# A change to a kernel

A Trainium2 kernel in Tile. Each change is traced through the code before it is run; then its result is given, and at the end why.

## The inputs

From the reference program:

~~~python
D_MODEL = 2048
BATCH = 1
SEQ = 256
DEPTH = 1
N_META = 16
SB_HEADS = 8
SB_HEAD_DIM = D_MODEL // 16
SB_WIDTH = SB_HEADS * SB_HEAD_DIM
POOL_WINDOWS = (2, 4, 8, 16)
POOL_GROUPS = len(POOL_WINDOWS)
POOL_WIDTH = D_MODEL // 2
POOL_GROUP_DIM = POOL_WIDTH // POOL_GROUPS
Q_BLOCK = 128
RMS_EPS = 1e-6
IN_SIZES = (SB_WIDTH, SB_WIDTH, SB_WIDTH, SB_WIDTH, POOL_WIDTH, POOL_WIDTH, D_MODEL, D_MODEL)
IN_COLS = sum(IN_SIZES)
CHUNK = 64
RET_HEADS = 8
RET_DK = D_MODEL // 16
RET_DV = D_MODEL // RET_HEADS
GDN_HEADS = 16
GDN_DK = D_MODEL // GDN_HEADS
GDN_DV = D_MODEL // GDN_HEADS
CONV_K = 4
XATTN_HEADS = 4
XATTN_DH = D_MODEL // XATTN_HEADS
MEM_TOKENS = 256
D_FF = 4 * D_MODEL
ROPE_THETA = 10000.0
NORM_EPS = 1e-6
GDN_QKV = 2 * GDN_HEADS * GDN_DK + GDN_HEADS * GDN_DV
IN_SPLITS = (RET_HEADS * RET_DK, RET_HEADS * RET_DK, RET_HEADS * RET_DV, RET_HEADS * RET_DV,
             GDN_QKV, GDN_HEADS, GDN_HEADS, GDN_HEADS * GDN_DV, D_MODEL, D_MODEL)
def setup_inputs(seed=0):
    out = dict(first_inputs(seed))
    for name, value in second_inputs(seed + 1).items():
        if name != "x":
            out[name + "_2"] = value
    return out
def setup_inputs(seed=0):
    import zlib
    import numpy as np
    out = dict(_drawn_inputs(seed))
    spreads = {}
    factors = {'norm_gain': 4.155,
     'norm_mix_g_2': 3.348,
     'ret_gn_g_2': 8.0,
     'gdn_norm_g_2': 8.0,
     'norm_x_g_2': 8.0,
     'norm_mem_g_2': 8.0,
     'norm_ffn_g_2': 13.912,
     'norm_final_g_2': 7.729}
    for name, (base, spread) in spreads.items():
        noise = np.random.default_rng([zlib.crc32(name.encode()), seed]).standard_normal(out[name].shape)
        drawn = base * np.exp(spread * noise) if base else spread * noise
        out[name] = jnp.asarray(drawn.astype(out[name].dtype))
    for name, factor in factors.items():
        out[name] = (out[name] * factor).astype(out[name].dtype)
    return out
~~~

## The kernel

This version passes the check below. Parts that the changes do not touch are left out, as marked.

~~~python
import math
from collections import defaultdict
from contextlib import ExitStack
import numpy as np
import concourse.bass as bass
import concourse.tile as tile
from concourse import mybir
F32 = mybir.dt.float32
F32R = mybir.dt.float32r
I32 = mybir.dt.int32
AF = mybir.ActivationFunctionType
ALU = mybir.AluOpType
# ... lines 13 to 15 left out
P = 128
D = 2048
KB = 16
SEQ = 256
META = 16
# ... lines 21 to 27 stand in the diff
        self.kind, self.w, self.c0, self.ncols, self.kblks = kind, w, c0, ncols, kblks
        self.act, self.evac, self.tokens = act, evac, tokens
        self.kper = CH // ncols
        self.nch = kblks // self.kper
        self.ps = None
        self.late = 0
class Kern:
    def __init__(self, tc, a, ctx, dbg=None):
        self.tc, self.nc, self.a, self.dbg = tc, tc.nc, a, dbg
        nc = tc.nc
        self.V, self.S, self.G, self.T, self.Q, self.QS = nc.vector, nc.scalar, nc.gpsimd, nc.tensor, nc.sync, nc.sync
        self.sb = ctx.enter_context(tc.tile_pool(name="sb", bufs=1))
        self.pm = ctx.enter_context(tc.tile_pool(name="pm", bufs=4, space=PSUM))
# ... lines 41 to 60 stand in the diff
        return self.sb.tile([P, n], F32, tag="tiny" if n <= 8 else "tinyL", bufs=48 if n <= 8 else 4, name=self.nm(s))
    def bank(self):
        return self.pside.tile([P, 512], F32, tag="side", name=self.nm("side"))
    def tt(self, out, x, y, op, eng=None):
        (eng or self.V).tensor_tensor(out=out, in0=x, in1=y, op=op)
    def mul(self, out, x, y, eng=None):
        self.tt(out, x, y, ALU.mult, eng)
    def add(self, out, x, y, eng=None):
        self.tt(out, x, y, ALU.add, eng)
    def stt(self, out, x, s, y, op0, op1):
        self.V.scalar_tensor_tensor(out=out, in0=x, scalar=s, in1=y, op0=op0, op1=op1)
    def ts(self, out, x, s1, s2, op0, op1=None):
        if op1 is None:
# ... lines 74 to 76 left out
    def act(self, out, x, f, scale=1.0, bias=0.0, accum=None):
        if accum is None:
            self.S.activation(out, x, f, bias=bias, scale=scale)
        else:
            self.S.activation(out, x, f, bias=bias, scale=scale, accum_out=accum)
    def mm(self, out, l, r, start=True, stop=True):
        self.T.matmul(out, l, r, start=start, stop=stop)
    def tr(self, out, x, n):
        self.T.transpose(out, x, self.ident[:n, :n])
    def powm(self, out, x, n, e=None):
        self.tt(out, x, self.mhalf[: x.shape[0], :n], ALU.pow, self.G)
    def dump(self, name, ap):
# ... lines 89 to 95 stand in the diff
        if overlap and len(groups) >= 2:
            g0, g1 = groups[:2]
            groups = groups[2:]
            e0 = (g0.nch * 3) // 4
            e1 = (g1.nch * 3) // 4
            for g, lo, hi in ((g0, 0, e0), (g1, 0, e1), (g0, e0, g0.nch), (g1, e1, g1.nch)):
                seq += [(g, i) for i in range(lo, hi)]
        for g in groups:
            seq += [(g, i) for i in range(g.nch)]
        return seq
    def load(self, ch):
        g, i = ch[:2]
        raw = self.sb.tile([P, CH], F32, tag="raw", bufs=N_RAW, name=self.nm("raw"))
        k0 = i * g.kper
        src = g.w[k0 * P : (k0 + g.kper) * P, g.c0 : g.c0 + g.ncols].rearrange("(k p) n -> p k n", p=P)
        self.Q.dma_start(raw.rearrange("p (k n) -> p k n", k=g.kper), src)
        return raw
    def upper(self, raw):
        hi = self.sb.tile([P, CH], F32R, tag="whi", bufs=N_HI, name=self.nm("whi"))
        self.S.copy(hi, raw)
        return raw, hi
    def lower(self, raw, hi):
        lo = self.sb.tile([P, CH], F32R, tag="wlo", bufs=N_LO, name=self.nm("wlo"))
        self.tt(lo, raw, hi.bitcast(F32), ALU.subtract)
        return hi, lo
    def product(self, g, i, hi, lo):
        n = g.ncols
        if g.ps is None:
            nb = 2 if g.kind == "S" else n // P
            g.ps = [self.pm.tile([P, 512], F32, tag="main", name=self.nm("main")) for _ in range(nb)]
        t0, t1 = g.tokens
        for part in range(2):
            for kk in range(g.kper):
                k = i * g.kper + kk
                xh, xl = g.act(k)
                first, last = part == 0 and k == 0, part == 1 and k == g.kblks - 1
                if g.kind == "S":
                    wh, wl = hi[:, kk * n : (kk + 1) * n], lo[:, kk * n : (kk + 1) * n]
                    for tb in range(2):
                        s = slice(t0 + tb * P, t0 + (tb + 1) * P)
                        if part == 0:
                            self.mm(g.ps[tb], xh[:, s], wh, first, False)
# ... lines 138 to 140 left out
                else:
                    for b in range(n // P):
                        s = slice(kk * n + b * P, kk * n + (b + 1) * P)
                        o = g.ps[b][:, : t1 - t0]
                        if part == 0:
                            self.mm(o, hi[:, s], xh[:, t0:t1], first, False)
                            self.mm(o, hi[:, s], xl[:, t0:t1], False, False)
                        else:
                            self.mm(o, lo[:, s], xh[:, t0:t1], False, last)
    def lane(self, gen, parity):
        self.lanes.append([gen, parity])
    def advance(self, which=None):
        for ln in list(self.lanes):
            if which is None or ln[1] == which or ln[1] == 2:
# ... lines 155 to 158 left out
    def run(self, seq):
        n = len(seq)
        raws, his, parts = {}, {}, {}
        seen = [0, 0, 0]
        def ahead(kind, j):
            while seen[kind] <= min(j, n - 1):
                c = seen[kind]
                seen[kind] += 1
                if kind == 0:
                    raws[c] = self.load(seq[c])
                elif kind == 1:
                    his[c] = self.upper(raws.pop(c))
                else:
                    parts[c] = self.lower(*his.pop(c))
# ... lines 173 to 179 left out
        for i in range(n):
# ... lines 181 to 185 left out
            if done is not None:
                done.evac(done.ps)
                done = None
            g, ch = seq[i]
            self.product(g, ch, *parts.pop(i))
            if ch == g.nch - 1:
                if g.late:
# ... lines 193 to 206 stand in the diff
        nc, V, G, a = self.nc, self.V, self.G, self.a
        self.S.preload_act_table_set("exp_and_others")
        self.ident = self.c("ident", [P, P])
# ... lines 210 to 228 left out
    def gains(self):
        a, Q = self.a, self.Q
# ... lines 231 to 233 left out
        Q.dma_start(st0, a["norm_gain"][0].rearrange("(k p) -> k p", p=P))
        ps = self.bank()
        self.tr(ps[:, :16], st0, 16)
        self.V.tensor_copy(self.gT0, ps[:, :16])
        def rest():
            r = 0
            for n, rows in (("norm_mix_g_2", 16), ("norm_x_g_2", 16), ("norm_mem_g_2", 16), ("norm_ffn_g_2", 16),
                            ("pool_scale", 8)):
                Q.dma_start(st[r : r + rows, :], a[n][0].rearrange("(k p) -> k p", p=P))
                self.gcol[n] = r
                r += rows
            yield
            yield
            ps = self.bank()
            self.tr(ps[:, :72], st, 72)
            self.V.tensor_copy(self.gT, ps[:, :72])
            self.ts(self.gT[:, 64:72], self.gT[:, 64:72], 0.5, None, ALU.mult)
        return rest
# ... lines 252 to 254 left out
    def conv_weights(self):
        a, Q = self.a, self.Q
# ... lines 257 to 259 left out
        for i in range(2):
            Q.dma_start(sts[i], rows[i * 96 : (i + 1) * 96, :])
        yield
        yield
        ps = self.bank()
# ... lines 265 to 267 left out
    def rope_tables(self):
        a, Q, V = self.a, self.Q, self.V
        pi_ = self.A("posi", dt=I32)
        Q.dma_start(pi_, a["positions_2"][0:1, :].to_broadcast([P, SEQ]))
        rc = self.c("ropec", [P, 2])
        Q.dma_start(rc, a["rope_const"])
        ang = self.B("ang", SEQ)
        n1 = self.B("n1", SEQ)
# ... lines 276 to 279 left out
        for span in (1024.0, 1.0):
            c = 2.0 * math.pi * span
            self.ts(n1, ang, 1.0 / c, magic, ALU.mult, ALU.add)
            self.ts(n1, n1, magic, None, ALU.subtract)
            rest = c
            for _ in range(3):
                m, e = math.frexp(rest)
                part = math.ldexp(round(m * 4096.0) / 4096.0, e)
                rest -= part
                self.stt(ang, n1, -part, ang, ALU.mult, ALU.add)
# ... lines 290 to 297 stand in the diff
        self.act(self.cosT, n1, AF.Sin)
        self.ts(self.sinT, self.sinT, rc[:, 1:2], None, ALU.mult)
        self.dump("cosT", self.cosT)
        self.dump("sinT", self.sinT)
    def rstd(self, out, ss, n, scale=1.0 / D, eps=1e-6, p=P):
        t = self.tiny("rs", n)
        self.ts(t[:p], ss, scale, eps, ALU.mult, ALU.add)
        self.powm(out, t[:p], n)
    def sumcols(self, out, parts, p=P):
        self.V.tensor_reduce(out=out, in_=parts, axis=AX.X, op=ALU.add)
    def bcast(self, out, cols):
        dgs = []
        for col, p in cols:
            dg = self.A("dg", P)
            self.ts(dg[:p, :p], self.ident[:p, :p], col, None, ALU.mult)
            dgs.append((dg, p))
# ... lines 314 to 318 left out
                o += p
            self.V.tensor_copy(out, ps[:, :o])
        self.at(1, product)
# ... lines 322 to 327 stand in the diff
            for tb in range(2):
                self.tr(ps[:, tb * P : (tb + 1) * P], nat[tb][:, j * P : (j + 1) * P], P)
            mk = self.W if wide else self.A
            hi, lo = mk("thi", dt=F32R), mk("tlo", dt=F32R)
            s = scale if gain is None else self.gain(gain, k0 + j)
            self.split_from(ps[:, :SEQ], s, hi, lo)
            store[k0 + j] = (hi, lo)
    def block1(self):
        a, Q, V, S, T = self.a, self.Q, self.V, self.S, self.T
        x, meta = a["x"][0], a["meta_tokens"]
        self.xn = [[None] * 4, [None] * 4]
        self.ss = self.c("ss", [P, 12])
        self.hT = {}
        metas = []
        self.metas = []
        for c in range(4):
# ... lines 344 to 350 stand in the diff
        for tb in range(2):
            self.Q.dma_start(self.xn[tb][c], x[tb * P : (tb + 1) * P, sl])
        self.Q.dma_start(self.metas[c], meta[:, sl])
    def block1_turn(self, c):
        for j in range(4):
            k = c * 4 + j
            ps = self.bank()
            for tb in range(2):
                self.tr(ps[:, META + tb * P : META + (tb + 1) * P], self.xn[tb][c][:, j * P : (j + 1) * P], P)
            self.tr(ps[:, :META], self.metas[c][:, j * P : (j + 1) * P], META)
            hi, lo = self.A("hhi", 272, F32R), self.A("hlo", 272, F32R)
            self.split_from(ps[:, :272], self.gain("norm_gain", k), hi, lo)
            self.hT[k] = (hi, lo)
    def norm1(self, c):
        self.V.memset(self.ss, 0.0) if c == 0 else None
        jk = self.B("junk")
        self.act(jk[:META], self.metas[c], AF.Square, accum=self.ss[:META, 8 + c : 9 + c])
        jk = self.B("junk")
        self.act(jk, self.xn[0][c], AF.Square, accum=self.ss[:, c : c + 1])
        jk = self.B("junk")
        self.V.tensor_tensor_reduce(out=jk, in0=self.xn[1][c], in1=self.xn[1][c], op0=ALU.mult, op1=ALU.add,
                                    scale=1.0, scalar=0.0, accum_out=self.ss[:, 4 + c : 5 + c])
# ... lines 373 to 378 left out
        self.at(1, self.norm1b)
# ... lines 380 to 384 left out
    def groups1(self):
# ... lines 386 to 391 left out
        def gate(store, tag):
# ... lines 393 to 417 left out
        def evv(b0):
            def evac(ps):
# ... lines 420 to 424 left out
                def later():
                    for b in range(2):
                        pb = self.bank()
                        self.tr(pb[:META, :P], ts_[b][:, :META], P)
                        for j in range(2):
                            self.tr(pb[:, (j + 1) * P : (j + 2) * P], ts_[b][:, META + j * P : META + (j + 1) * P], P)
                        vn = self.B("vN")
                        S = self.S
                        S.copy(vn[:META, :P], pb[:META, :P])
                        S.copy(vn[:, P : 3 * P], pb[:, P : 3 * P])
                        self.vN[b0 + b] = vn
# ... lines 436 to 483 left out
        self.act(th, t, AF.Tanh, scale=0.5)
# ... lines 485 to 488 left out
    def attention(self, heads):
        for h in heads:
# ... lines 491 to 544 left out
            hi, lo = hl[:, 0:256], hl[:, 256:512]
# ... lines 546 to 549 left out
    def pooling(self):
# ... lines 551 to 553 left out
        for j in range(8):
# ... lines 555 to 564 left out
            while w < 2 ** (g + 1):
                t = self.A("win", 272)
                lo = 2 * w - 1
                self.add(t[:, lo:272], cur[:, lo:272], cur[:, lo - w : 272 - w], self.G)
# ... lines 569 to 572 left out
            self.stt(t, cur[:, META:272], 1.0 / w, u[:, META:272], ALU.mult, ALU.subtract)
            pooled[j] = t
            yield
        while len(self.sgp) < 8 or len(self.oA) < 8:
            yield
        sgp = {}
        for j in range(8):
            self.silu2(sgp, j, self.sgp.pop(j))
            if j % 2:
                yield
        while len(sgp) < 8:
            yield
        for g in range(4):
            for d in range(2):
# ... lines 587 to 591 left out
                self.stt(o, ps[:, :256], self.gain("pool_scale", j), sgp.pop(j), ALU.mult, ALU.mult)
                hi, lo = self.A("ohi", dt=F32R), self.A("olo", dt=F32R)
                self.S.copy(hi, o)
                self.tt(lo, o, hi.bitcast(F32), ALU.subtract)
                self.oP[j] = (hi, lo)
                yield
    def groups_out1(self):
        gs = []
        self.y = [[None] * 4, [None] * 4]
        self.h2T = {}
        self.ssa = self.c("ssa", [P, 16])
        w = self.a["w_out"][0]
        for g in range(4):
            def evac(ps, g=g):
                fg = self.B("fg")
                self.QS.dma_start(fg, self.a["final_gain"][g * 512 : (g + 1) * 512].unsqueeze(0).to_broadcast([P, 512]))
                nat = []
                self.yd = getattr(self, "yd", None) or [self.dr.tile([P, D], F32, tag=f"yd{tb}", name=f"yd{tb}") for tb in range(2)]
# ... lines 610 to 627 stand in the diff
            gs.append(Group("S", w, g * 512, 512, 16, lambda k: self.mT[k], evac))
        return gs
    def norm12(self):
        s = self.tiny("s", 4)
        self.sumcols(s, self.ssa.rearrange("p (a b) -> p a b", b=4))
# ... lines 633 to 635 left out
        def second():
            t = self.tiny("t")
            self.mul(t, self.rx1, self.rx1)
            self.mul(t, t, s[:, 2:4])
            self.rstd(r2, t, 2)
        self.at(1, second)
        self.at(2, lambda: self.norm12b(r2))
    def norm12b(self, r2):
        self.r12 = self.c("r12", [P, 2])
# ... lines 645 to 651 stand in the diff
        gab = self.A("gab", p=32)
        self.mul(gab, ps[0][:32, :SEQ], self.rB2[:32])
        z, l, th = self.A("gz", p=32), self.A("gl", p=32), self.A("gth", p=32)
        self.ts(z, gab, self.dtb, None, ALU.add)
        self.act(th, gab, AF.Tanh, scale=0.5)
# ... lines 657 to 660 left out
        self.act(l, l, AF.Exp, scale=-1.0)
# ... lines 662 to 665 left out
        def part2():
# ... lines 667 to 674 left out
            self.at(1, part3)
        def part3():
# ... lines 677 to 689 left out
            self.tt(self.egl, b[:, 32:48], self.gN[:, 0, :], ALU.subtract)
            self.act(self.egl, self.egl, AF.Exp)
            gr = self.A("gr", p=16)
            self.S.copy(gr, b[:16, P : 3 * P])
            self.grd = self.dr.tile([16, SEQ], F32, tag="grd", name="grd")
            self.QS.dma_start(self.grd, gr)
            self.flags.add("g")
        self.at(1, part2)
    def conv_silu(self, ps, blk, dst, key):
# ... lines 699 to 703 left out
        def scale():
# ... lines 705 to 720 left out
    def gdn_m(self, batch):
        V, G = self.V, self.G
# ... lines 723 to 727 left out
        def one(hh):
# ... lines 729 to 737 left out
            def s1():
# ... lines 739 to 741 left out
                for tb, s in enumerate(halves):
                    jk = self.A("jk", P)
                    V.tensor_tensor_reduce(out=jk, in0=ps[:, s], in1=self.ident, op0=ALU.mult, op1=ALU.add,
                                           scale=1.0, scalar=0.0, accum_out=kss[:, tb : tb + 1])
# ... lines 746 to 779 left out
        mb = [self.B("mb", p=64) for _ in range(2)]
# ... lines 781 to 789 left out
        for j in range(31):
            tj = v3(t[j // 16])[:, j % 16, 0 : j + 1]
            for o in range(2):
# ... lines 793 to 798 left out
                self.mul(w, v3(mb[o])[:, i0:16, j : j + 1].to_broadcast([64, m, j + 1]),
# ... lines 800 to 803 left out
        for o in range(2):
            self.QS.dma_start(rows(td, o), t[o])
            for o2 in range(2):
                self.S.copy(v3(mb[o])[:, :, 16 * o2 : 16 * o2 + 16],
# ... lines 808 to 810 left out
        for o in range(2):
            self.QS.dma_start(rows(xd, o), mb[o])
        yield
        self.flags.add(f"inv{batch}")
    def gdn(self, heads):
        V, G, S = self.V, self.G, self.S
        for h in heads:
            batch, hh = h // 8, h % 8
            while f"inv{batch}" not in self.flags or h not in self.gq or h not in self.gv:
                yield
            td, xd = self.td[batch], self.xd[batch]
            u = slice(2 * hh, 2 * hh + 2)
            x, t = self.W("X"), self.A("T", P)
# ... lines 824 to 828 left out
            self.QS.dma_start(gb, self.grd[h : h + 1, :].to_broadcast([P, SEQ]))
            for c in range(4):
                s = slice(32 * c, 32 * (c + 1))
                self.QS.dma_start(x3[s, :, s], xd[u, c].rearrange("u i j -> i u j"))
                if c < 3:
                    o = slice(32 * (c % 2), 32 * (c % 2) + 32)
                    self.QS.dma_start(t3[s, :, o], td[u, c].rearrange("u i j -> i u j"))
            yield
            k, q, v, m = self.gk.pop(h), self.gq.pop(h), self.gv.pop(h), self.gm.pop(h)
            dt, qs = self.A("dt"), self.A("qsq")
            for tb in range(2):
                s = slice(tb * P, (tb + 1) * P)
                self.act(dt[:, s], gb[:, s], AF.Relu, scale=-1.0, bias=self.gN[:, tb, h : h + 1])
            self.act(dt, dt, AF.Exp, scale=-1.0)
            self.act(qs, q, AF.Square)
            d3 = dt.rearrange("p (a b) -> p a b", a=2)
# ... lines 845 to 850 stand in the diff
                self.mm(b2[0:32, 384 + 32 * tb : 416 + 32 * tb], m3[32:64, tb, 0:32], x3[32:64, tb, 32:64])
                self.mm(b2[64:96, 384 + 32 * tb : 416 + 32 * tb], m3[96:128, tb, 64:96], x3[96:128, tb, 96:128])
            for tb in range(2):
                s = slice(tb * P, (tb + 1) * P)
                self.tr(b2[:, s], v[:, s], P)
            self.tr(b2[:, 256:384], k[:, 0:P], P)
            for tb in range(2):
                s = slice(tb * P, (tb + 1) * P)
                self.mm(b1[:, s], k[:, s], q[:, s])
            for tb in range(2):
                s = slice(tb * P, (tb + 1) * P)
# ... lines 862 to 865 left out
            rv, kd, at = self.A("rv"), self.A("kd", P), self.A("at")
            for tb in range(2):
                s = slice(tb * P, (tb + 1) * P)
                self.act(rv[:, s], b2[:, s], AF.Copy, scale=self.ha[:, h, tb : tb + 1])
            self.act(kd, b2[:, 256:384], AF.Copy, scale=self.egl[:, h : h + 1])
            self.mul(at, b1[:, 0:256], dt)
# ... lines 872 to 876 left out
            for tb in range(2):
                s, o = slice(32 * tb, 32 * tb + 32), slice(32 * tb, 32 * tb + 32)
# ... lines 879 to 883 left out
            S.copy(t3[32:64, :, 0:32], pv[32:64])
# ... lines 885 to 928 left out
            jk = self.A("jk")
# ... lines 930 to 948 left out
    def rope(self, ps, store, key):
        t, rot = self.A("rt"), self.A("rot")
        self.mul(t, ps[:, :SEQ], self.rB2)
# ... lines 952 to 954 left out
        def turn():
            self.mul(rot, rot, self.sinT, self.G)
            self.mul(t, t, self.cosT)
        def finish():
            self.add(t, t, rot)
            self.at(1, lambda: store.__setitem__(key, t))
        self.at(2, swap)
        self.at(5, turn)
        self.at(7, finish)
    def retention(self):
        V = self.V
        for h in range(8):
            while h not in self.rq or h not in self.rk or (0, h // 2) not in self.rv:
# ... lines 968 to 970 left out
            q, k = self.rq.pop(h), self.rk.pop(h)
# ... lines 972 to 976 left out
            self.mul(s[:, 0:256], b[:, 0:256], dt)
            self.mul(s[:, 256:384], b[:, 256:384], dt[:, 0:P])
            yield
            b = self.bank()
            c = slice((h % 2) * 256, (h % 2) * 256 + 256)
            rv0, rv1 = self.rv[(0, h // 2)], self.rv[(1, h // 2)]
# ... lines 983 to 987 left out
                V.bn_stats(out=st[:, tb * 6 : tb * 6 + 6], in_=b[:, tb * 256 : tb * 256 + 256])
                V.bn_aggr(out=mv[:, 2 * tb : 2 * tb + 2], in_=st[:, tb * 6 : tb * 6 + 6])
            self.rstd(rs, mv[:, 1:4:2], 2, 1.0, 1e-5)
# ... lines 991 to 998 stand in the diff
            yield
    def groups2(self):
        a = self.a
        w = a["w_in_2"][0]
        hact = lambda k: self.h2T[k]
        self.gk, self.gq, self.gv, self.gm = {}, {}, {}, {}
        self.rq, self.rk, self.rv = {}, {}, {}
        self.td, self.xd = {}, {}
        self.yg = [[None] * 4, [None] * 4]
        self.yr = [[None] * 4, [None] * 4]
# ... lines 1009 to 1013 left out
        def conv(store, base, h0):
            def evac(ps):
                for b in range(2):
                    self.conv_silu(ps[b], base // P + h0 + b, store, h0 + b)
            return evac
# ... lines 1019 to 1025 stand in the diff
        for batch in range(2):
            if batch:
                for g in range(4):
                    gs.append(Group("S", w, 2048 + g * 512, 512, 16, hact, evv(g)))
            for j in range(4):
                h = batch * 8 + 2 * j
                gs.append(Group("W", w, qkv + 2048 + h * P, 256, 16, hact, conv(self.gk, 2048, h)))
                if h == 2:
                    gs.append(Group("W", w, 12288, P, 16, hact, self.gdn_gates))
            for j in range(4):
                h = batch * 8 + 2 * j
                gs.append(Group("W", w, qkv + h * P, 256, 16, hact, conv(self.gq, 0, h)))
                gs.append(Group("W", w, qkv + 4096 + h * P, 256, 16, hact, conv(self.gv, 4096, h)))
        def evr(store, h0):
            def evac(ps):
                for b in range(2):
                    self.rope(ps[b], store, h0 + b)
            return evac
        for j in range(4):
            gs.append(Group("W", w, j * 256, 256, 16, hact, evr(self.rq, 2 * j)))
            gs.append(Group("W", w, 1024 + j * 256, 256, 16, hact, evr(self.rk, 2 * j)))
        self.m2T = {}
        for g in range(4):
            c = g * 512
            def evs(ps, g=g, y=None, n=None, gn=False):
                assert getattr(self, n) >= (2 if n == "yrn" else 4) * (g + 1), (n, g, self.step)
# ... lines 1052 to 1055 left out
                for tb in range(2):
                    self.act(ths[tb], ps[tb], AF.Tanh, scale=self.hr12[:, tb : tb + 1])
                def rest():
                    for tb in range(2):
                        th, yt = ths[tb], y[tb][g]
                        self.stt(th, th, 1.0, ps[tb], ALU.add, ALU.mult)
                        self.stt(yt, th, self.hr12[:, tb : tb + 1], yt, ALU.mult, ALU.mult)
                def rest2():
                    for tb in range(2):
                        self.mul(y[tb][g], y[tb][g], gnb)
                self.at(1, rest)
                if gn:
                    self.at(3, rest2)
            def evg(ps, g=g, y=None, last=False):
                ths = [self.B("th") for _ in range(2)]
                for tb in range(2):
                    self.act(ths[tb], ps[tb], AF.Tanh, scale=self.hr12[:, tb : tb + 1])
                def rest():
                    for tb in range(2):
                        yt, yr = y[tb][g], self.yr[tb][g]
                        self.stt(yt, ths[tb], 1.0, yt, ALU.add, ALU.mult)
                        if last:
                            self.add(yr, yr, yt)
                self.at(0, rest)
                if last:
                    nat = [self.yr[tb][g] for tb in range(2)]
                    self.at(1, lambda: self.transposed(nat, g * 4, self.m2T, None, 0.5, False))
            import functools as ft
            gs.append(Group("S", w, 4096 + c, 512, 16, hact, ft.partial(evs, y=self.yr, n="yrn", gn=True)))
            gs.append(Group("S", w, 14368 + c, 512, 16, hact, ft.partial(evg, y=self.yr)))
# ... lines 1086 to 1091 stand in the diff
        r = self.c(rname, [P, 4])
# ... lines 1093 to 1101 stand in the diff
                    else:
                        self.add(y, ps[tb], y)
                nat = [self.y[tb][g] for tb in range(2)]
                self.at(1, lambda: self.transposed(nat, g * 4, store, gain, wide=first))
                def sq():
                    for tb in range(2):
                        jk = self.B("junk")
                        self.act(jk, nat[tb], AF.Square, accum=ssp[:, tb * 4 + g : tb * 4 + g + 1])
# ... lines 1110 to 1114 left out
                self.at(1, sq)
            gs.append(Group("S", w, g * 512, 512, 16, act, evac))
        return gs, r
    def memory(self):
        a = self.a
        self.memT = {}
        ssm = self.c("ssm", [P, 8])
        self.rm = self.c("rm", [P, 2])
        for c in range(4):
            nat = []
            for tb in range(2):
                t = self.B("mem")
                self.Q.dma_start(t, a["mem_2"][0, tb * P : (tb + 1) * P, c * 512 : (c + 1) * 512])
# ... lines 1128 to 1134 stand in the diff
        s = self.tiny("s")
        self.sumcols(s, ssm.rearrange("p (a b) -> p a b", b=4))
        self.rstd(self.rm, s, 2)
        self.rBm = self.A("rBm")
        yield
        self.bcast(self.rBm, [(self.rm[:, 0:1], P), (self.rm[:, 1:2], P)])
    def groups_x(self):
        a = self.a
        mact = lambda k: self.memT[k]
        self.KT, self.xq, self.Vm, self.oX = {}, {}, {}, {}
        wkv, wq = a["w_xkv_2"][0], a["w_xq_2"][0]
        gk, gq, gv = [], [], []
# ... lines 1147 to 1168 stand in the diff
        V, S = self.V, self.S
        sc = None
        for h in range(4):
            while 4 * h + 3 not in self.xq or 4 * h + 3 not in self.KT or "r3" not in self.flags:
                yield
            if sc is None:
                sc = self.c("xsc", [P, 4])
                self.ts(sc[:, 0:2], self.r3[:, 0:2], 512 ** -0.5, None, ALU.mult)
                self.ts(sc[:, 2:4], self.r3[:, 0:2], -(512 ** -0.5), None, ALU.mult)
# ... lines 1178 to 1185 stand in the diff
                self.xq.pop(4 * h + d), self.KT.pop(4 * h + d)
            mx, sm, rc = self.tiny("mx"), self.tiny("sm"), self.tiny("rc")
            self.V.tensor_reduce(out=mx, in_=b.rearrange("p (a b) -> p a b", a=2), axis=AX.X, op=ALU.max)
            self.mul(mx, mx, sc[:, 2:4])
            p = self.B("p")
            for tb in range(2):
                s = slice(tb * 256, tb * 256 + 256)
                self.act(p[:, s], b[:, s], AF.Exp, scale=sc[:, tb : tb + 1], bias=mx[:, tb : tb + 1], accum=sm[:, tb : tb + 1])
            V.reciprocal(out=rc, in_=sm)
            for tb in range(2):
                s = slice(tb * 256, tb * 256 + 256)
                self.ts(p[:, s], p[:, s], rc[:, tb : tb + 1], None, ALU.mult)
            yield
            b = self.bank()
# ... lines 1200 to 1220 stand in the diff
                self.oX[4 * h + d] = (hi, lo)
                if d % 2:
                    yield
    def groups_ff(self):
# ... lines 1225 to 1230 left out
        for sl in range(4):
            acts = {}
            g1, g2 = [], []
            for j in range(8):
                def ev1(ps, j=j, acts=acts):
                    for b in range(2):
                        rl, v = self.A("rl"), self.A("rv")
                        hi, lo = self.W("fhi", dt=F32R), self.W("flo", dt=F32R)
                        self.act(rl, ps[b][:, :SEQ], AF.Relu)
                        def sq(b=b, rl=rl, v=v, hi=hi):
                            self.stt(v, ps[b][:, :SEQ], 0.0, rl, ALU.max, ALU.mult)
                            self.act(hi, rl, AF.Square)
                        def low(b=b, v=v, hi=hi, lo=lo):
                            self.tt(lo, v, hi.bitcast(F32), ALU.subtract)
                            acts[2 * j + b] = (hi, lo)
                        self.at(0, sq)
                        self.at(1, low)
                g1.append(Group("W", w1, sl * D + j * 256, 256, 16, lambda k: self.h4T[k], ev1))
            for g in range(4):
                def ev2(ps, g=g, sl=sl):
                    if sl == 0 and g == 0:
                        self.mul(rr, self.r4[:, 0:2], self.r4[:, 0:2])
                    if sl == 3:
                        fg = self.B("fg")
                        self.QS.dma_start(fg, a["norm_final_g_2"][g * 512 : (g + 1) * 512].unsqueeze(0).to_broadcast([P, 512]))
                    for tb in range(2):
                        y = self.y[tb][g]
                        self.stt(y, ps[tb], rr[:, tb : tb + 1], y, ALU.mult, ALU.add)
                        if sl == 3:
                            jk = self.B("junk")
                            self.act(jk, y, AF.Square, accum=ssf[:, tb * 4 + g : tb * 4 + g + 1])
                    if sl == 3:
                        for tb in range(2):
                            z = self.B("z")
                            self.mul(z, self.y[tb][g], fg)
                            self.y[tb][g] = z
                    if sl == 3 and g == 3:
                        s, r5 = self.tiny("s"), self.tiny("r5")
                        self.sumcols(s, ssf.rearrange("p (a b) -> p a b", b=4))
                        self.rstd(r5, s, 2)
                        for gg in range(4):
                            for tb in range(2):
# ... lines 1273 to 1275 left out
                                else:
                                    self.act(y, y, AF.Copy, scale=r5[:, 0:1])
                                self.Q.dma_start(out[tb * P : (tb + 1) * P, gg * 512 : (gg + 1) * 512], y)
                g2.append(Group("S", w2[sl * D : (sl + 1) * D], g * 512, 512, 16, lambda k, acts=acts: acts[k], ev2))
            seqs += self.order(g1, sl == 0) + self.order(g2, True)
        return seqs
    def small_inputs(self):
        a, Q, V = self.a, self.Q, self.V
# ... lines 1284 to 1290 left out
        Q.dma_start(self.dtb[:16], a["gdn_dt_bias_2"][0].unsqueeze(1))
        Q.dma_start(self.alog[:16], a["gdn_a_log_2"][0].unsqueeze(1))
        self.gnB = self.c("gnB", [P, P])
        Q.dma_start(self.gnB, a["gdn_norm_g_2"][0:1, :].to_broadcast([P, P]))
        yield
        yield from self.rope_tables()
    def main(self):
# ... lines 1298 to 1300 left out
        g1 = self.groups1()
        g1[0].late = 4
        for c in range(4):
# ... lines 1304 to 1315 stand in the diff
        seq += self.order(g, True)
        seq += self.groups_ff()
        def later(gen, step):
            while self.step < step:
                yield
            yield from gen
        self.lane(self.small_inputs(), 2)
        self.lane(self.attention(range(0, 8, 2)), 0)
        self.lane(self.attention(range(1, 8, 2)), 1)
        self.lane(self.pooling(), 2)
        self.lane(self.gdn_m(0), 2)
        self.lane(self.gdn_m(1), 2)
# ... lines 1328 to 1337 stand in the diff
        Kern(tc, a, ctx, dbg).main()
_INS = ["x", "meta_tokens", "norm_gain", "w_in", "pool_w", "pool_scale", "w_attn_up", "w_pool_up", "w_out", "final_gain",
        "mem_2", "positions_2", "norm_mix_g_2", "w_in_2", "conv_w_2", "gdn_a_log_2", "gdn_dt_bias_2", "ret_gn_g_2",
        "gdn_norm_g_2", "w_out_2", "norm_x_g_2", "norm_mem_g_2", "w_xq_2", "w_xkv_2", "w_xo_2", "norm_ffn_g_2", "w_ff1_2",
# ... lines 1342 to 1346 left out
    same = (m // 64) == (n // 64)
# ... lines 1348 to 1352 left out
def kernel(**inputs):
# ... lines 1354 to 1362 left out
    aps["out"] = nc.dram_tensor("out_y", (1, SEQ, D), F32, kind="ExternalOutput").ap()
# ... lines 1364 to 1367 left out
~~~

## The check

Each version is built for the chip and then run in the instruction-level simulator with its race detector on. The run must end, and the outputs must be finite and agree with the reference within bounds. A version can fail by a data race, a semaphore race, a deadlock, NaN or inf, wrong values, a read of memory that it has not written, or a refusal by the build. The simulator fills memory that was never written with NaN and refuses most reads of bytes that still belong to an earlier tile. Tile gives a tile its slot at its first write; tiles of one tag take their slots in the order in which the code first writes them, while other ready work may be reordered; a deadlock over slots is found when the kernel is built.

## Change 1, to the kernel above

~~~diff
--- before.py
+++ after.py
@@ -21,7 +21,8 @@
 CH = 1024
 N_RAW, N_HI, N_LO = 4, 4, 3
 PF, AHEAD = 6, 2
-N_W, N_A, N_H, N_B = 40, 54, 18, 26
+N_W, N_H, N_Y = 40, 18, 8
+FLEX = ((48, 17), (54, 14), (76, 5))
 NEG = -1.0e30
 class Group:
     def __init__(self, kind, w, c0, ncols, kblks, act, evac, tokens=(0, SEQ)):
@@ -41,20 +42,32 @@
         self.pside = ctx.enter_context(tc.tile_pool(name="pside", bufs=4, space=PSUM))
         self.dr = ctx.enter_context(tc.tile_pool(name="dr", bufs=1, space=DRAM))
         self.uid = 0
+        self.phase(0)
         self.step = 0
         self.todo = defaultdict(list)
         self.lanes = []
         self.flags = set()
+        self.turn = self.called = -1
     def nm(self, s):
         self.uid += 1
         return f"{s}_{self.uid}"
     def A(self, s, n=SEQ, dt=F32, p=P):
-        tag, bufs = ("W", N_W) if n > SEQ else ("A", N_A) if n > P else ("H", N_H)
-        return self.sb.tile([p, n], dt, tag=tag, bufs=bufs, name=self.nm(s))
+        if n > SEQ or n <= P:
+            tag, bufs = ("W", N_W) if n > SEQ else ("H", N_H)
+            return self.sb.tile([p, n], dt, tag=tag, bufs=bufs, name=self.nm(s))
+        return self.flex.tile([p, n], dt, tag="A", bufs=self.fx[0], name=self.nm(s))
     def W(self, s, n=SEQ, dt=F32):
         return self.sb.tile([P, n], dt, tag="W", bufs=N_W, name=self.nm(s))
     def B(self, s, n=512, dt=F32, p=P):
-        return self.sb.tile([p, n], dt, tag="B", bufs=N_B, name=self.nm(s))
+        return self.flex.tile([p, n], dt, tag="B", bufs=self.fx[1], name=self.nm(s))
+    def Y(self, s):
+        return self.sb.tile([P, 512], F32, tag="Y", bufs=N_Y, name=self.nm(s))
+    def phase(self, i):
+        if i:
+            self.flexes.close()
+        self.fx = FLEX[i]
+        self.flexes = ExitStack()
+        self.flex = self.flexes.enter_context(self.tc.tile_pool(name=f"flex{i}", bufs=1))
     def c(self, s, shape, dt=F32):
         return self.sb.tile(shape, dt, tag=s, bufs=1, name=self.nm(s))
     def tiny(self, s, n=2):
@@ -89,7 +102,13 @@
         if self.dbg is not None and name in self.dbg:
             self.Q.dma_start(self.dbg[name], ap)
     def at(self, delay, fn):
-        self.todo[self.step + delay].append(fn)
+        self.todo[max(self.step + delay, self.called + 1)].append(fn)
+    def call(self):
+        fns = self.todo[self.step]
+        while fns:
+            fns.pop(0)()
+        del self.todo[self.step]
+        self.called = self.step
     def order(self, groups, overlap):
         seq = []
         groups = list(groups)
@@ -193,14 +212,12 @@
                     self.at(g.late, lambda g=g: g.evac(g.ps))
                 else:
                     done = g
-            for fn in self.todo.pop(self.step, []):
-                fn()
+            self.call()
             self.advance(i % 2)
             self.step += 1
         done.evac(done.ps)
         while self.todo or self.lanes:
-            for fn in self.todo.pop(self.step, []):
-                fn()
+            self.call()
             self.advance()
             self.step += 1
     def constants(self):
@@ -290,8 +307,8 @@
             self.stt(ang, n1, -rest, ang, ALU.mult, ALU.add)
             yield
         self.ts(ang, ang, -math.pi, math.pi, ALU.max, ALU.min)
-        self.cosT = self.A("cosT")
-        self.sinT = self.A("sinT")
+        self.cosT = self.c("cosT", [P, SEQ])
+        self.sinT = self.c("sinT", [P, SEQ])
         self.act(self.sinT, ang, AF.Sin)
         self.act(n1, ang, AF.Abs)
         self.ts(n1, n1, -1.0, math.pi / 2, ALU.mult, ALU.add)
@@ -322,6 +339,16 @@
     def split_from(self, src, scale, hi, lo):
         self.act(hi, src, AF.Copy, scale=scale)
         self.stt(lo, src, scale, hi.bitcast(F32), ALU.mult, ALU.subtract)
+    def parts(self, x, hi, lo, store, key):
+        self.S.copy(hi, x)
+        def rest():
+            self.tt(lo, x, hi.bitcast(F32), ALU.subtract)
+            self.at(1, lambda: store.__setitem__(key, (hi, lo)))
+        self.at(0, rest)
+    def mm3(self, out, l, r, start, stop):
+        self.mm(out, l[0], r[0], start, False)
+        self.mm(out, l[0], r[1], False, False)
+        self.mm(out, l[1], r[0], False, stop)
     def transposed(self, nat, k0, store, gain, scale=None, wide=True):
         for j in range(4):
             ps = self.bank()
@@ -344,7 +371,7 @@
             m = self.B("xm", p=META)
             self.metas.append(m)
             for tb in range(2):
-                self.xn[tb][c] = self.B("x")
+                self.xn[tb][c] = self.Y("x")
     def block1_load(self, c):
         x, meta = self.a["x"][0], self.a["meta_tokens"]
         sl = slice(c * 512, (c + 1) * 512)
@@ -610,18 +637,20 @@
                 for tb in range(2):
                     x1 = self.xn[tb][g]
                     self.add(x1, ps[tb], x1)
-                    y = self.B("y")
-                    self.mul(y, x1, fg)
-                    self.y[tb][g] = y
-                    nat.append(y)
-                self.at(1, lambda: self.transposed(nat, g * 4, self.h2T, "norm_mix_g_2"))
+                    jk = self.B("junk")
+                    self.act(jk, x1, AF.Square, accum=self.ssa[:, tb * 4 + g : tb * 4 + g + 1])
+                def gained():
+                    for tb in range(2):
+                        y = self.y[tb][g] = self.B("y")
+                        self.mul(y, self.xn[tb][g], fg)
+                        nat.append(y)
                 def sq():
                     for tb in range(2):
                         jk = self.B("junk")
-                        self.act(jk, self.xn[tb][g], AF.Square, accum=self.ssa[:, tb * 4 + g : tb * 4 + g + 1])
-                        jk = self.B("junk")
                         self.act(jk, self.y[tb][g], AF.Square, accum=self.ssa[:, 8 + tb * 4 + g : 9 + tb * 4 + g])
                         self.QS.dma_start(self.yd[tb][:, g * 512 : (g + 1) * 512], self.y[tb][g])
+                self.at(0, gained)
+                self.at(1, lambda: self.transposed(nat, g * 4, self.h2T, "norm_mix_g_2"))
                 self.at(1, sq)
                 if g == 3:
                     self.at(2, self.norm12)
@@ -645,7 +674,7 @@
         self.mul(self.r12, self.rx1, r2)
         self.hr12 = self.c("hr12", [P, 2])
         self.ts(self.hr12, self.r12, 0.5, None, ALU.mult)
-        self.rB2 = self.A("rB2")
+        self.rB2 = self.c("rB2", [P, SEQ])
         self.bcast(self.rB2, [(self.r12[:, 0:1], P), (self.r12[:, 1:2], P)])
     def gdn_gates(self, ps):
         V, a = self.V, self.a
@@ -845,6 +874,9 @@
             G.affine_select(out=d3, in_=d3, pattern=[[0, 2], [1, P]], compare_op=ALU.is_ge, fill=0.0, base=0,
                             channel_multiplier=-1)
             yield
+            while self.turn == self.step:
+                yield
+            self.turn = self.step
             b1, b2 = self.bank(), self.bank()
             m3 = m.rearrange("p (a b) -> p a b", a=2)
             for tb in range(2):
@@ -991,8 +1023,7 @@
             yield
             g = h // 2
             for tb in range(2):
-                if self.yr[tb][g] is None:
-                    self.yr[tb][g] = self.B("yr")
+                self.yr[tb][g] = self.rv[(tb, g)]
                 self.ts(self.yr[tb][g][:, c], b[:, tb * 256 : tb * 256 + 256], mv[:, 2 * tb : 2 * tb + 1], rs[:, tb : tb + 1],
                         ALU.subtract, ALU.mult)
             self.yrn += 1
@@ -1019,7 +1050,7 @@
         def evv(g):
             def evac(ps):
                 for tb in range(2):
-                    t = self.B("rv")
+                    t = self.Y("rv")
                     self.act(t, ps[tb], AF.Copy, scale=self.r12[:, tb : tb + 1])
                     self.rv[(tb, g)] = t
             return evac
@@ -1086,6 +1117,12 @@
             gs.append(Group("S", w, 12320 + c, 512, 16, hact, ft.partial(evs, y=self.yg, n="ygn")))
             gs.append(Group("S", w, 16416 + c, 512, 16, hact, ft.partial(evg, y=self.yg, last=True)))
         return gs
+    def reload(self, g=0):
+        for tb in range(2):
+            self.y[tb][g] = self.Y("y")
+            self.Q.dma_start(self.y[tb][g], self.yd[tb][:, g * 512 : (g + 1) * 512])
+        if g < 3:
+            self.at(3, lambda: self.reload(g + 1))
     def residual_groups(self, w, act, first, store, gain, rname):
         gs = []
         ssp = self.c(rname + "ss", [P, 8])
@@ -1093,9 +1130,6 @@
         for g in range(4):
             def evac(ps, g=g):
                 for tb in range(2):
-                    if first:
-                        self.y[tb][g] = self.B("y")
-                        self.Q.dma_start(self.y[tb][g], self.yd[tb][:, g * 512 : (g + 1) * 512])
                     y = self.y[tb][g]
                     if first:
                         self.stt(y, y, self.rx1[:, tb : tb + 1], ps[tb], ALU.mult, ALU.add)
@@ -1128,7 +1162,7 @@
                 nat.append(t)
             for _ in range(4):
                 yield
-            self.transposed(nat, c * 4, self.memT, "norm_mem_g_2", wide=False)
+            self.transposed(nat, c * 4, self.memT, "norm_mem_g_2", wide=0)
             for tb in range(2):
                 jk = self.B("junk")
                 self.act(jk, nat[tb], AF.Square, accum=ssm[:, tb * 4 + c : tb * 4 + c + 1])
@@ -1147,22 +1181,23 @@
         for j in range(8):
             def evk(ps, j=j):
                 for b in range(2):
-                    t = self.W("KT")
+                    t = self.A("KT")
+                    hi, lo = self.W("Khi", dt=F32R), self.W("Klo", dt=F32R)
                     self.mul(t, ps[b][:, :SEQ], self.rBm)
-                    self.KT[2 * j + b] = t
+                    self.parts(t, hi, lo, self.KT, 2 * j + b)
             gk.append(Group("W", wkv, j * 256, 256, 16, mact, evk))
             def evq(ps, j=j):
                 for b in range(2):
-                    t = self.A("xq")
-                    self.S.copy(t, ps[b][:, :SEQ])
-                    self.xq[2 * j + b] = t
+                    hi, lo = self.A("xqh", dt=F32R), self.A("xql", dt=F32R)
+                    self.parts(ps[b][:, :SEQ], hi, lo, self.xq, 2 * j + b)
             gq.append(Group("W", wq, j * 256, 256, 16, lambda k: self.h3T[k], evq))
         for g in range(4):
             def evv(ps, g=g):
                 for tb in range(2):
-                    t = self.B("Vm")
-                    self.act(t, ps[tb], AF.Copy, scale=self.rm[:, tb : tb + 1])
-                    self.Vm[(tb, g)] = t
+                    for e in range(2):
+                        hi, lo = self.A("Vh", dt=F32R), self.A("Vl", dt=F32R)
+                        self.split_from(ps[tb][:, e * 256 : e * 256 + 256], self.rm[:, tb : tb + 1], hi, lo)
+                        self.Vm[(tb, g, e)] = (hi, lo)
             gv.append(Group("S", wkv, D + g * 512, 512, 16, mact, evv))
         return gk, gq, gv
     def cross(self):
@@ -1178,8 +1213,8 @@
             b = self.bank()
             for tb in range(2):
                 for d in range(4):
-                    self.mm(b[:, tb * 256 : tb * 256 + 256], self.xq[4 * h + d][:, tb * P : (tb + 1) * P], self.KT[4 * h + d],
-                            d == 0, d == 3)
+                    q = [t[:, tb * P : (tb + 1) * P] for t in self.xq[4 * h + d]]
+                    self.mm3(b[:, tb * 256 : tb * 256 + 256], q, self.KT[4 * h + d], d == 0, d == 3)
                 if tb == 0:
                     yield
             for d in range(4):
@@ -1200,21 +1235,20 @@
             for mb in range(2):
                 for tb in range(2):
                     self.tr(b[:, mb * 256 + tb * P : mb * 256 + (tb + 1) * P], p[:, tb * 256 + mb * P : tb * 256 + (mb + 1) * P], P)
-            pT = self.B("pT")
-            S.copy(pT, b)
-            self.pT[h] = pT
+            for mb in range(2):
+                self.parts(b[:, mb * 256 : mb * 256 + 256], self.W("pTh", dt=F32R), self.W("pTl", dt=F32R), self.pT, (mb, h))
             yield
     def cross_out(self):
         for h in range(4):
-            while h not in self.pT or (1, h) not in self.Vm:
+            while (1, h) not in self.pT or (1, h, 1) not in self.Vm:
                 yield
-            pT = self.pT.pop(h)
-            v0, v1 = self.Vm.pop((0, h)), self.Vm.pop((1, h))
+            yield
+            pT = [self.pT.pop((mb, h)) for mb in range(2)]
             for d in range(4):
                 b = self.bank()
-                s = slice(d * P, (d + 1) * P)
-                self.mm(b[:, 0:256], v0[:, s], pT[:, 0:256], True, False)
-                self.mm(b[:, 0:256], v1[:, s], pT[:, 256:512], False, True)
+                for mb in range(2):
+                    v = [t[:, (d % 2) * P : (d % 2 + 1) * P] for t in self.Vm[(mb, h, d // 2)]]
+                    self.mm3(b[:, 0:256], v, pT[mb], mb == 0, mb == 1)
                 hi, lo = self.W("xhi", dt=F32R), self.W("xlo", dt=F32R)
                 self.S.copy(hi, b[:, :256])
                 self.tt(lo, b[:, :256], hi.bitcast(F32), ALU.subtract)
@@ -1304,12 +1338,15 @@
             self.todo[2 + c // 2].append(lambda c=c: self.norm1(c))
         seq = self.order(g1, False)
         seq += self.order(self.groups_out1(), True)
+        self.todo[len(seq) + 5].append(lambda: self.phase(1))
         seq += self.order(self.groups2(), True)
+        self.todo[len(seq) - 1].append(self.reload)
         self.h3T, self.h4T = {}, {}
         self.pT = {}
         g, self.r3 = self.residual_groups(self.a["w_out_2"][0], lambda k: self.m2T[k], True, self.h3T, "norm_x_g_2", "r3")
         mark = len(seq)
         seq += self.order(g, True)
+        self.todo[len(seq) + 4].append(lambda: self.phase(2))
         gk, gq, gv = self.groups_x()
         seq += self.order(gq, True) + self.order(gk, False) + self.order(gv, False)
         g, self.r4 = self.residual_groups(self.a["w_xo_2"][0], lambda k: self.oX[k], False, self.h4T, "norm_ffn_g_2", "r4")
@@ -1328,10 +1365,11 @@
         for j in range(4):
             self.lane(self.gdn(range(j, 16, 4)), j % 2)
         self.lane(self.retention(), 0)
-        self.lane(later(self.memory(), mark + 34), 2)
+        self.lane(later(self.memory(), mark + 37), 2)
         self.lane(self.cross(), 0)
         self.lane(self.cross_out(), 1)
         self.run(seq)
+        self.flexes.close()
 def build(tc, a, dbg=None):
     with ExitStack() as ctx:
         ctx.enter_context(tc.manual_schedule())
~~~

### Trace

1. Hunks in order.
- Constants: `N_A`, `N_B` go; `N_Y = 8` and `FLEX = ((48, 17), (54, 14), (76, 5))` come.
- `A` (128 < n <= 256) and `B` allocate from `self.flex` with `self.fx` counts; `Y` is a new 2 KiB tag with 8 slots; `phase(i)` closes one flex pool and opens the next.
- `at`/`call`: the todo list of a step is drained in place.
- `cosT`, `sinT`, `rB2` become one-slot constants.
- `parts`, `mm3`: three-product helpers on F32R pairs.
- `x` and `rv` move to `Y`; `yr` aliases `rv`.
- `groups_out1`: `gained` is postponed to `at(0)`.
- `gdn`: a `turn` gate comes before two banks are taken.
- `reload` fetches `y` into `Y` tiles ahead of the residual evacuations.
- `memory`: `wide=0`.
- `groups_x`, `cross`, `cross_out`: K, q, V and pT become hi/lo pairs in tags W and A.
- `main`: phase 1 and phase 2 switches, the reload, memory at `mark + 37`, and a final close.

2. Space. Before: A 54 x 1 KiB + B 26 x 2 KiB = 106 KiB. After: the largest flex is 76 + 10 = 86 KiB (phases 0 and 1: 82). Adding Y 16 KiB and three 1 KiB constants gives 105 KiB. The total does not grow.

3. `at` and `call`. An `at(0)` issued inside `call` at step s has `called = s - 1`, so it goes to `todo[s]`, the list being drained, and runs. An `at(0)` from a lane after `call` goes to s+1. Nothing is stranded on these paths.

4. Does anything from flex 0 survive `phase(1)` at L+5, L being the sequence length after out1? The last out1 group evacuates at step L: `gained` at L, `transposed` and `sq` at L+1, `norm12` at L+2, `second` at L+3, `norm12b` at L+4. `bcast` queues its product at L+5 behind the phase lambda; it uses `dg` (tag H, pool `sb`) and writes `rB2`, now a constant. The trigonometric tables are constants too. `h2T` is wide, tag W. The printed tiles close here; where `dtb` and `alog` are allocated is left out.

5. Tag Y. Eight `x` tiles fill it; their last printed reads are in `gained`, before the `rv` evacuations. Retention head 2g reads columns 0..255 of both `rv` tiles by matmul, then writes only those columns through `self.yr[tb][g][:, c]`; head 2g+1 does the same with 256..511. No head overwrites columns that another still needs.

6. `reload`. With L2 the length after groups2, it runs at L2-1, L2+2, L2+5 and L2+8. The last `yr` pair (g=3) is transposed at L2+1, so reload(3) asks for its slots after their last reader in the code. First use: the residual groups have 8 chunks each, order g0 0-5, g1 0-5, g0 6-7, so g0 ends at index 13 and evacuates at L2+14. All eight `y` tiles are loaded by code that comes earlier.

7. `phase(2)` at L2+36. The last residual group evacuates at L2+32, with `transposed` (wide, W) and `sq` at L2+33. The first `evq` comes after chunk index 6 of gq, at L2+39, and memory starts at L2+37. So both allocate from flex 2: A has 76 slots, B has 5.

8. Memory under B = 5. Each turn takes two `mem` and two `junk`; the following turn's `mem` waits for reads already written above it. Four turns of four yields transpose at L2+41, 45, 49 and 53, ahead of the first gk product at L2+64. This closes.

9. A in phase 2: `memT` 32, xq pairs 32, `rBm` 1 and two transient `KT` make 67 of 76. V pairs (32) start around L2+104, when heads 0 to 2 have already popped their xq pairs. For W, the oX pairs reach 32, and pT for the last head adds 4, so 36 of 40.

10. New operands: `mm3` takes F32R pairs written by ScalarE copies and VectorE subtracts, both of which may read PSUM. `parts` publishes the pair one step after the subtract. Each accumulation runs from `start` on the first product to `stop` on the last, in one bank. No fault seen.

11. Who else takes B in phase 2? The feed-forward does, untouched by the diff. In `ev2` with `sl == 3`: `fg = self.B("fg")`, two `jk = self.B("junk")`, then for each tb `z = self.B("z")`, `self.mul(z, self.y[tb][g], fg)` and `self.y[tb][g] = z`. How long does a `z` live? It is next read only under `if sl == 3 and g == 3`, where it is scaled by `r5` and sent by `self.Q.dma_start(out[...], y)`. So all eight `z` tiles must be live together, and `FLEX[2]` gives B five slots. No fourth phase exists, and `z` does not use tag Y.

12. By hand. g=0: fg, jk, jk, z00, z10 fill five slots; fg becomes free after its readers, both jk after the activations that write them. g=1: fg, jk and jk take the three free slots; z01 and z11 take the two freed by the jk. Once the `mul`s have read fg, four slots hold z00, z10, z01, z11. g=2: fg takes the fifth slot. The next `junk` needs a slot: fg is freed only after `self.mul(z, ..., fg)`, whose `z` comes after the junk in the tag's order and needs a slot itself. The four old `z` are freed only by the output DMAs behind g=3's `r5`, which needs g=2's and g=3's `ssf` columns, and those are accumulated by these same junk activations. The cycle is closed. Even without junk and fg, the sixth `z` would have no slot.

13. Can reordering break it? Other ready work cannot free a `z`: its release follows the output DMA, which depends on `r5`, and `r5` on every `ssf` column. In the old code B had 26 slots, so the eight `z` fitted.

14. Weighing. The space, phase boundaries, Y reuse, reload order and cross pairs close on the printed lines. The B tag in phase 2 does not: eight tiles have to be held in five slots, on every schedule. The forecast is a slot deadlock in the last feed-forward slice, found when the kernel is built, before any value is computed.

Verdict before the run: it deadlocks (chance of passing: 4 in 100).

### Result

The version deadlocked.

~~~text
DeadlockException: Deadlock detected!
Tile junk_5479_28929 (needed by I-28930, InstActivation from kernel.py::94) is waiting for a slot of tag 'B' of pool 'flex2' (bufs=5); all of that tag's slots are held by fg_5478_28926, z_5439_28728, z_5440_28730, z_5450_28776, z_5451_28778.
Tile raw_5488_28970 (needed by I-28971, InstDMACopy from kernel.py::130) is waiting for a slot of tag 'raw' of pool 'sb' (bufs=4); all of that tag's slots are held by raw_5469_28884, raw_5472_28902, raw_5475_28920, raw_5485_28952.
If the tiles on a line above must be live at the same time, raise bufs= for their tag or give some of them another tag.
  line 1402, in kernel: with tile.TileContext(nc) as tc:
~~~

## Trying a fix

Step 12 found this fault: `junk_5479_28929` waits on `flex2` tag B (bufs=5), held by `fg_5478_28926` and four `z`, from `z_5439_28728` to `z_5451_28778`. The raw line is likely a consequence. The eight `y` tiles already have eight Y slots, so scaling them in place cures it.

~~~diff
--- before.py
+++ after.py
@@ -1296,7 +1296,5 @@
                     if sl == 3:
                         for tb in range(2):
-                            z = self.B("z")
-                            self.mul(z, self.y[tb][g], fg)
-                            self.y[tb][g] = z
+                            self.mul(self.y[tb][g], self.y[tb][g], fg)
                     if sl == 3 and g == 3:
                         s, r5 = self.tiny("s"), self.tiny("r5")
~~~

Each final group now takes only `fg` and two `junk` from the five B slots, and all three are freed without `r5`. The result stays in the `y` tile from `reload`. The Square is written before the product, so Tile keeps the sum of squares on the unscaled data. Space is unchanged. The remaining risk is a value error or race in the new cross pairs or at the pool switches, which the deadlock kept from being run. Chance of passing: 86 in 100.

The patched version passed the check.

The pass confirms the cause and clears what the deadlock had hidden: the cross pairs, pool switches and values hold in the check, though the patched version was not run on a chip. The patch cures the fault for the check. The in-place multiply waits for the Square's read of `y`, a read that the separate `z` did not have to wait for; it needs no extra slot and keeps all of the change's aims.

## Why change 1 failed

The rule is that tiles of one tag which must be live together need as many slots. It comes from the last reader: each `z` is read last by an output DMA behind `r5`, and `r5` needs the `ssf` columns of all four groups. The `z` lines also stood in the earlier passing kernel, where `N_B = 26` covered all eight; `FLEX` took that away in phase 2.

On a chip. The build stops while the instructions are being ordered, so no program exists and nothing reaches a chip.

The trace in hindsight. The cause is right; steps 11 and 12 decide it and hold. Step 4 left the allocation of `dtb` and `alog` open, and step 9's timing of the pops leans on `advance`, which is partly left out. The patched version leaves those lines as they were and passes, so neither stops the build or the check; the failing run alone does not reach the check.

To carry over. When a tag's slot count is cut for one phase, list every allocation of that tag in the phase, untouched code included, and count how many of its tiles must be live at once, among them those whose last reader waits for a result of later groups.
